# Modulated transformer block: two attention kinds, long convolution, gated feed-forward network

A Trainium2 kernel in Tile, and a series of changes to it. Each change is traced through the code, then its result is given.

The kernel computes one block on 512 tokens: modulation, a long convolution beside two kinds of attention, an output projection with a residual, and a gated feed-forward network. In the projections and the feed-forward network each float32 matmul operand is split into a high and a low `F32R` part, and `mm3` adds three products of those parts into PSUM. Their weights stream in by `dma`, are split by ScalarE, VectorE and GpSimd, and pass through pools whose tags have fixed slot counts. From attention to the feed-forward loop, PSUM is shared by tags `y` (1 slot), `t` (3 slots) and `s` (2 slots of 1024 columns). The framework derives waits from the tile accesses, and `tc.manual_schedule` keeps the named engines in code order in the attention and projection stretches.

## The inputs

The reference program's inputs, by name, type and shape:

~~~text
x: float32 [1, 512, 1024]
c: float32 [1, 1024]
ctx: float32 [1, 256, 1024]
c_ctx: float32 [1024]
norm1_g: float32 [1, 1024]
norm2_g: float32 [1, 1024]
w_mod: float32 [1, 1024, 6144]
b_mod: float32 [1, 6144]
w_in: float32 [1, 1024, 2816]
qn_a: float32 [1, 64]
kn_a: float32 [1, 64]
qn_d: float32 [1, 64]
kn_d: float32 [1, 64]
lam_q1: float32 [1, 64]
lam_k1: float32 [1, 64]
lam_q2: float32 [1, 64]
lam_k2: float32 [1, 64]
hy_conv_w: float32 [1, 3, 768]
hy_conv_b: float32 [1, 768]
hy_fw1: float32 [1, 33, 64]
hy_fb1: float32 [1, 64]
hy_fw2: float32 [1, 64, 64]
hy_fb2: float32 [1, 64]
hy_fw3: float32 [1, 64, 1024]
hy_fb3: float32 [1, 1024]
hy_freq: float32 [1, 64]
hy_bias: float32 [1, 2, 256]
g_out: float32 [1, 1024]
w_out: float32 [1, 1024, 1024]
w_up: float32 [1, 1024, 5632]
ffn_conv_w: float32 [1, 3, 2816]
ffn_conv_b: float32 [1, 2816]
w_down: float32 [1, 2816, 1024]
~~~

## The kernel

This version passes the check below. Parts that the changes do not touch are left out, as marked.

~~~python
import math
import numpy as np
import concourse.bass as bass
import concourse.tile as tile
from concourse import mybir
F32 = mybir.dt.float32
F32R = mybir.dt.float32r
AF = mybir.ActivationFunctionType
ALU = mybir.AluOpType
AX = mybir.AxisListType
PSUM = bass.MemoryType.PSUM
NOSYNC = mybir.DependencyInfo(mybir.DependencyClass.NoSync, mybir.DependencyReason.DATA)
P = 128
POOL_COMBINE = lambda tt: True
WO_LO = "ppppvvvv"
D_C, D_T, D_V = 1, 3, 5
LATE = 16
UP_AT, UP_AHEAD, UP_NEXT = 4, 5, 5
UP_LAG = 2
ROT = 2
FD = 1
PREP_AT, VA_AT, HY_AT = (0, 4, 7, 12, 17), 13, (2, 3)
MOD2 = (0, 0, 1, 1, 2, 2, 2, 2, 2, 2, 2, 2, 2, 2, 2, 1)
WO_AT = (24, 26, 28)
TAIL = (2, 0, 0, 0, 0, 0, 7, 0, 0, 2)
EVAC_A = lambda c, hh: True
D = 1024
T = 512
TC = 256
NK = D // P
FF = 2816
NFF = FF // P
EPS = 1e-6
LAM_INIT = 0.8 - 0.6 * math.exp(-0.3 * 0)
QK_SCALE = 64 ** -0.5
C_C, C_CC, C_N1, C_N2, C_HW, C_HB, C_GO, C_BM, C_FB1, C_FB2, C_FREQ, C_LAM, C_BS, NCOL = (
    0, 8, 16, 24, 32, 50, 56, 64, 96, 97, 98, 99, 103, 119)
def block_kernel(tc, x, ctxt, small, ffs, wmod1, wmod2, whyd, wqkvd, woutd, wupd, wdownd,
                 fw1d, fw2d, fw3d, hbiasd, gains, identd, zTd, decayd, dftd, coefd, roped, out, dbg=None):
    nc = tc.nc
    V, S, G, T_ = nc.vector, nc.scalar, nc.gpsimd, nc.tensor
    dma = nc.sync.dma_start
    def pool(name, bufs=1, side="left", space=None):
        kw = dict(name=name, bufs=bufs, reuse_waits="tile")
        if space is not None:
            kw["space"] = space
        else:
            kw["side"] = side
        cm = tc.tile_pool(**kw)
        p = cm.__enter__()
        p_close[id(p)] = cm
        return p
    p_close = {}
    def close(p):
        p_close.pop(id(p)).__exit__(None, None, None)
    def f(ap):
        return ap.bitcast(F32)
    def hi_of(dst, src, eng):
        if eng == "a":
            return S.copy(dst, src)
        elif eng == "v":
            V.tensor_copy(dst, src)
        else:
            G.tensor_scalar(dst, src, 1.0, 0.0, ALU.mult, ALU.add)
    def lo_of(dst, src, hi, eng):
        e = V if eng == "v" else G
        return e.tensor_tensor(dst, src, f(hi), ALU.subtract)
    def mm3(o, ah, al, bh, bl, start, stop):
        i0 = T_.matmul(o, ah, bh, start=start, stop=False)
        T_.matmul(o, ah, bl, start=False, stop=False)
        return i0, T_.matmul(o, al, bh, start=False, stop=stop)
    class Bank:
        def __init__(self, tile_):
            self.t, self.last = tile_, None
        def mm3(self, o, ah, al, bh, bl, stop):
            i0, i1 = mm3(o, ah, al, bh, bl, self.last is None, stop)
            if self.last is not None:
                tc.add_manual_dep(i0.ins, self.last.ins.name, NOSYNC, reason="order in the bank")
            self.last = i1
# ... lines 80 to 86 left out
    def pa(name):
        return psB.tile([P, 512], F32, tag="a", bufs=3, name=name)
    def pt(name):
        return psB.tile([P, 512], F32, tag="t", bufs=3, name=name)
    def pp(name):
        return psB.tile([P, 512], F32, tag="p", bufs=2, name=name)
    def big(name, shape=(P, 1024)):
        t = tmp.tile([P, 1024], F32, tag="b", bufs=4, name=name)
        return t
    class Stream:
        def __init__(self, pl, units, heng, leng, rb=3, hb=2, tag="w", rpl=None):
            self.pl, self.units, self.heng, self.leng = pl, units, heng, leng
            self.rb, self.hb, self.tag = rb, hb, tag
            self.rpl, self.rtag = (rpl, "wr") if rpl is not None else (pl, tag + "r")
            self.raw, self.split = {}, {}
        def load(self, i):
            if i < len(self.units) and i not in self.raw:
                r = self.rpl.tile([P, 1024], F32, tag=self.rtag, bufs=self.rb, name=f"{self.tag}r{i}")
                dma(r, self.units[i])
                self.raw[i] = r
        def prep(self, i):
            if i < len(self.units) and i not in self.split:
                self.load(i)
                r = self.raw[i]
                h = self.pl.tile([P, 1024], F32R, tag=self.tag + "h", bufs=self.hb, name=f"{self.tag}h{i}")
                l = self.pl.tile([P, 1024], F32R, tag=self.tag + "l", bufs=self.hb, name=f"{self.tag}l{i}")
                hi_of(h, r, self.heng(i))
                lo_of(l, r, h, self.leng(i))
                self.split[i] = (h, l)
        def get(self, i, ahead=None):
            a = self.hb if ahead is None else ahead
            for j in range(i, i + a):
                self.prep(j)
            for j in range(i + a, i + a + self.rb - 1):
                self.load(j)
            return self.split[i]
    fil = pool("fil", side="right")
    fil1 = pool("fil1", side="right")
    smA = fil1.tile([NCOL, P], F32, name="smA")
    dma(smA, small)
    ident = cst.tile([P, P], F32, name="ident")
    dma(ident, identd)
    zT = fil1.tile([33, T], F32, name="zT")
    dma(zT, zTd)
    fw1 = fil1.tile([33, 64], F32, name="fw1")
    dma(fw1, fw1d)
    rowt = [fil.tile([2, 512], F32, tag="rows", bufs=1, name=f"rows{n}") for n in range(3)]
    mraw = {}
    def mod1_load(*units):
        for i in units:
            mraw[i] = raw1.tile([P, 1024], F32, tag="r", bufs=7, name=f"mraw{i}")
            ins = dma(mraw[i], wmod1[i])
        return ins
    def mod1_spare(i, pl, nm, shape):
        r = pl.tile(shape, F32, tag=nm, bufs=1, name=f"mraw{i}")
        r2 = r.rearrange("p a c -> p (a c)")
        for j in range(r2.shape[1] // 1024):
            mraw[i + j] = r2[:, j * 1024:(j + 1) * 1024]
            dma(mraw[i + j], wmod1[i + j])
    mod1_load(4)
    fw2 = fil1.tile([P, 64], F32, name="fw2")
# ... lines 148 to 150 left out
    fw3 = fil1.tile([65, 1024], F32, name="fw3")
    dma(fw3, fw3d)
    mod1_load(6)
    decay = fil1.tile([P, 4, 256], F32, name="decay")
    dma(decay, decayd.rearrange("(a p) c -> p a c", p=P))
    hbias = fil.tile([1, 512], F32, name="hbias")
# ... lines 157 to 159 left out
    ones = cst.tile([P, P], F32, name="ones")
    V.memset(ones, 1.0)
    epsc = cst.tile([P, 1], F32, name="epsc")
    V.memset(epsc, EPS)
    mhalf = cst.tile([P, 64], F32, name="mhalf")
    V.memset(mhalf, -0.5)
    def rstd_of(o, ss, n, k):
        G.tensor_scalar(o, ss, 1.0 / n, EPS, ALU.mult, ALU.add)
        G.tensor_tensor(o, o, mhalf[:, :k], ALU.pow)
    cols = cst.tile([P, NCOL], F32, name="cols")
# ... lines 170 to 172 left out
    sv = cst.tile([P, 16], F32, name="sv")
    S.activation(sv, cols[:, C_C:C_C + 16], AF.Silu)
    scol = cst.tile([P, 8, 2], F32, name="scol")
    for v in range(2):
        V.tensor_copy(scol[:, :, v], sv[:, 8 * v:8 * v + 8])
    TWO_PI = 2.0 * math.pi
# ... lines 179 to 181 left out
    MAGIC = 1.5 * 2.0 ** 23
    PI_LO = 3.1415925
    def ftmp(name):
        return fil.tile([P, 512], F32, tag="tmp", bufs=9, name=name)
    def sin_layer(dst, ps, bcol, name):
        ar, kk = ftmp(name + "a")[:, :256], ftmp(name + "k")[:, :256]
        V.tensor_scalar(ar, ps, cols[:, bcol:bcol + 1], cols[:, C_FREQ:C_FREQ + 1], ALU.add, ALU.mult)
        V.tensor_scalar(kk, ar, 1.0 / TWO_PI, MAGIC, ALU.mult, ALU.add)
        V.tensor_scalar(kk, kk, -MAGIC, None, ALU.add)
        for cw in (CW1, CW2, CW3):
            V.scalar_tensor_tensor(ar, kk, -cw, ar, ALU.mult, ALU.add)
        ins = V.tensor_scalar(ar, ar, PI_LO, -PI_LO, ALU.min, ALU.max)
        for o, i in dst:
            S.activation(o, ar[i], AF.Sin)
        return ins
    mps = pp("modc")
    def mod1_columns(n):
        for i in range(4):
            c = 8 + 8 * n + 2 * i
            T_.matmul(mps[:, c:c + 2], rowt[n][:, i * P:(i + 1) * P], ident[0:2, 0:2], start=True, stop=True)
    def mod1_steps():
        for n in range(3):
            t0 = pt(f"mod{n}")
            for k in range(8):
                w = mraw[4 + 4 * n + k // 2]
                T_.matmul(t0[0:2], scol[:, k], w[:, (k % 2) * 512:(k % 2 + 1) * 512], start=k == 0, stop=k == 7)
                if k == 1 and n:
                    mod1_columns(n - 1)
                if k == 7:
                    S.copy(rowt[n], t0[0:2])
                yield
    macc = [raw1.tile([P, 512], F32, name=f"mac{v}") for v in range(2)]
    def shift_step(u):
        for k in (2 * u, 2 * u + 1):
            r = mraw[u][:, (k % 2) * 512:(k % 2 + 1) * 512]
            for v in range(2):
                w = sv[:, 8 * v + k:8 * v + k + 1]
                if k == 0:
                    V.tensor_scalar(macc[v], r, w, None, ALU.mult)
                else:
                    ins = V.scalar_tensor_tensor(macc[v], r, w, macc[v], ALU.mult, ALU.add)
        return ins
    def shift_sums():
        for i in range(4):
            for v in range(2):
                T_.matmul(mps[:, 2 * i + v:2 * i + v + 1], macc[v][:, i * P:(i + 1) * P], ones[:, 0:1],
                          start=True, stop=True)
    mod1_run = mod1_steps()
    def mod1(n):
        for _ in range(n):
            next(mod1_run, None)
    dft = {}
    names = ("ce", "se", "co", "so", "ceT", "seT")
    def load_dft(g):
        pl, tg, bf = (raw1, "r", 7) if g < 2 else (wp, "wr", 3)
        stage = pl.tile([P, 1024], F32, tag=tg, bufs=bf, name=f"dft_{g}")
        st = stage.rearrange("p (m a f) -> p m a f", m=2, a=2)
        dma(st, dftd[2 * g:2 * g + 2].rearrange("m (a p) f -> p m a f", p=P))
        h = dfp.tile([P, 2, 2, 256], F32R, name=f"dfh{g}")
        l = dfp.tile([P, 2, 2, 256], F32R, name=f"dfl{g}")
        hi_of(h, st, "a")
        lo_of(l, st, h, "p")
        for j in range(2):
            dft[names[2 * g + j]] = (h[:, j], l[:, j])
    ss = cst.tile([P, 6], F32, name="ss1")
    sx = cst.tile([P, 2, 6], F32, name="sx1")
    rs = cst.tile([P, 6], F32, name="rs1")
    xn = {}
    def normalise(a):
        xo = big(f"xo{a}")
        dma(xo, x[a * P:(a + 1) * P, :] if a < 4 else ctxt[(a - 4) * P:(a - 3) * P, :])
        for j in range(2):
            junk = ftmp(f"xs{a}{j}") if a < 4 else hm_of(f"xs{a}{j}")
            S.activation(junk, xo[:, j * 512:(j + 1) * 512], AF.Square, accum_out=sx[:, j, a:a + 1])
        G.tensor_tensor(ss[:, a:a + 1], sx[:, 0, a:a + 1], sx[:, 1, a:a + 1], ALU.add)
        rstd_of(rs[:, a:a + 1], ss[:, a:a + 1], D, 1)
        G.tensor_scalar(xo, xo, rs[:, a:a + 1], 0.0, ALU.mult, ALU.add)
        xn[a] = xo
    A14 = dfp.tile([P, 5, 512], F32, name="A14")
    A2 = dfp.tile([P, 4, 512], F32, name="A2")
    coef = dfp.tile([P, 4, 6], F32, name="coef")
    rn = dfp.tile([P, 512], F32, name="rn")
    last = [None] * 6
    fold = {"s": {}, "d": {}}
    def fold_of(kind, i):
        src = sd[:, :, "sd".index(kind)]
        for nm, op, e in (("p", ALU.add, V), ("m", ALU.subtract, G if i else V)):
            o = ftmp(f"fp{kind}{nm}{i}")
            e.tensor_tensor(o, src[:, i], src[:, i + 2], op)
            h = fop.tile([P, 512], F32R, tag=f"fh{nm}{i}", bufs=1, name=f"fh{kind}{nm}{i}")
            l = fop.tile([P, 512], F32R, tag=f"fl{nm}{i}", bufs=1, name=f"fl{kind}{nm}{i}")
            last[0] = hi_of(h, o, "a")
            last[1] = lo_of(l, o, h, "v" if kind == "s" or nm == "p" else "p")
            fold[kind][nm, i] = (h, l)
    def transform(o, mat, m, src, parts=(1, 0)):
        mh, ml = dft[mat]
        for i in parts:
            h, l = src(i)
            mm3(o, mh[:, i, m * P:(m + 1) * P], ml[:, i, m * P:(m + 1) * P], h, l, i == 1, i == 0)
# ... lines 281 to 318 left out
    h1 = fil1.tile([P, 256], F32, name="h1")
    sin_layer([(h1, slice(0, P))], t0[:, :256], C_FB1, "s1")
    mod1(2)
    h2 = fil1.tile([65, T], F32, name="h2")
# ... lines 323 to 336 left out
    sd = fil.tile([P, 4, 2, 512], F32, name="sd")
    hf0 = fil.tile([P, 512], F32, name="hf0")
# ... lines 339 to 355 left out
    def filter_norm(n):
        T_.matmul(l1, ones, hsum[aorder[n]], start=n == 0, stop=n == 3)
# ... lines 358 to 377 left out
    nrm = fil.tile([P, 512], F32, name="nrm")
# ... lines 379 to 404 left out
    modc = cst.tile([P, 16, 2], F32, name="modc")
    mv = mps[:, :32].rearrange("p (i v) -> p i v", v=2)
    V.tensor_tensor(modc, mv, cols[:, C_BS:C_BS + 16].unsqueeze(2).broadcast_to([P, 16, 2]), ALU.add)
    gs1 = cst.tile([P, 2, 8], F32, name="gs1")
# ... lines 409 to 412 left out
    hTh = hTp.tile([P, NK, T], F32R, name="hTh")
    hTl = hTp.tile([P, NK, T], F32R, name="hTl")
    hm_of = lambda name: tmp.tile([P, 512], F32, tag="hm", bufs=2, name=name)
# ... lines 416 to 427 left out
    cTh = cTp.tile([P, NK, TC], F32R, name="cTh")
    cTl = cTp.tile([P, NK, TC], F32R, name="cTl")
    hyp = pool("hyp", side="right")
    yhn = qk.tile([P, 4, 256], F32, tag="yhn", bufs=1, name="yhn")
    pmh = hyp.tile([P, 4, 256], F32R, tag="pmh", bufs=1, name="pmh1")
    pml = hyp.tile([P, 4, 256], F32R, tag="pml", bufs=1, name="pml1")
    xg = [hyp.tile([P, 4, 256], F32, name=f"xg{i}") for i in range(2)]
# ... lines 435 to 437 left out
    for u in range(6):
# ... lines 439 to 446 left out
        ut = hyp.tile([P, T], F32, tag="ut", bufs=2, name=f"ut{u}")
# ... lines 448 to 451 left out
        fo = hyp.tile([P, T], F32, tag="fo", bufs=1, name=f"ufo{u}")
# ... lines 453 to 475 left out
    def conv(order, pmh, pml):
        oc = slice(order * 256, (order + 1) * 256)
        PM = {"P": Bank(pp(f"P{order}")), "M": Bank(pp(f"M{order}"))}
        for mt in range(4):
# ... lines 480 to 486 left out
            t1 = hyp.tile([P, 2, 256], F32, tag="t1", bufs=2, name=f"t1{order}{mt}")
            t2 = hyp.tile([P, 2, 256], F32, tag="t2", bufs=2, name=f"t2{order}{mt}")
# ... lines 489 to 492 left out
            yh_ = hyp.tile([P, 2, 256], F32R, tag="yh", bufs=2, name=f"yh{order}{mt}")
            yl_ = hyp.tile([P, 2, 256], F32R, tag="yl", bufs=2, name=f"yl{order}{mt}")
# ... lines 495 to 502 left out
        ms = hyp.tile([P, 512], F32, tag="t1", bufs=2, name=f"ms{order}")
# ... lines 504 to 506 left out
        for a, op, e in ((0, ALU.add, V), (2, ALU.subtract, G)):
            t = hyp.tile([P, 512], F32, tag="t2", bufs=2, name=f"pm{order}{a}")
# ... lines 509 to 512 left out
    pmh2 = hyp.tile([P, 4, 256], F32R, tag="pmh", bufs=1, name="pmh2")
    pml2 = hyp.tile([P, 4, 256], F32R, tag="pml", bufs=1, name="pml2")
    fl = lambda t, a: t[:, a:a + 2].rearrange("p a c -> p (a c)")
    for a, op in ((0, ALU.add), (2, ALU.subtract)):
        t = hyp.tile([P, 512], F32, tag="t2", bufs=2, name=f"zf{a}")
# ... lines 518 to 521 left out
    ssh = cst.tile([P, 4], F32, name="ssh")
    for a in range(4):
        t = hyp.tile([P, 512], F32, tag="t1", bufs=2, name=f"yhsq{a}")
        S.activation(t[:, :256], yhn[:, a], AF.Square, accum_out=ssh[:, a:a + 1])
    rsh = cst.tile([P, 4], F32, name="rsh")
# ... lines 527 to 534 left out
    qd = qk.tile([P, 4, 512], F32, tag="qd", bufs=1, name="qd")
    qa = qk.tile([P, 4, 256], F32, tag="qa", bufs=1, name="qa")
    kd = [vy.tile([P, 6, 256], F32, tag=f"kd{i}", bufs=1, name=f"kd{i}") for i in range(2)]
    ka = vy.tile([P, 6, P], F32, name="ka")
    gbc = tmp.tile([P, 4, 64], F32, name="gbc")
    for i in range(4):
        dma(gbc[:, i, :], gains[i:i + 1, :].broadcast_to([P, 64]))
    rope = tmp.tile([P, 2, 4, 64], F32, name="rope")
    dma(rope, roped.rearrange("s (a p) d -> p s a d", p=P))
    def tables(i):
        a = tmp.tile([P, 4, 64], F32, tag="cg", bufs=2, name=f"cg{i}")
        b = tmp.tile([P, 4, 64], F32, tag="sg", bufs=2, name=f"sg{i}")
        gb = gbc[:, i:i + 1, :].broadcast_to([P, 4, 64])
        with tc.issue_after(hT_end[1].ins):
            G.tensor_tensor(a, rope[:, 0], gb, ALU.mult)
            G.tensor_tensor(b, rope[:, 1], gb, ALU.mult)
        return a, b
    QADD = G
    def y_tile(name):
        return yp.tile([P, 2, T], F32R, tag="y", bufs=8, name=name)
    def rows_of(t, n):
        return t.rearrange("p a c -> p (a c)")[:, :n]
    def stack_q(name, tiles, ps, early, res):
# ... lines 558 to 562 left out
        else:
            qhl = att.tile([P, 2, T], F32R, tag="qhl", bufs=1, name="qhl" + name)
            qs = att.tile([P, 2, T], F32R, tag="qs", bufs=2, name="qs" + name)
# ... lines 566 to 575 left out
    def stack_k(name, tiles, ps, early, res):
        if early:
            kh, kl, *ks = (rows_of(y_tile(f"{n}{name}"), 768) for n in ("kh", "kl", "ks0", "ks1"))
        else:
            kh = att.tile([P, 768], F32R, tag="kh", bufs=1, name="kh" + name)
            kl = att.tile([P, 768], F32R, tag="kl", bufs=2, name="kl" + name)
            ks = att.tile([P, 2, 768], F32R, tag="ks", bufs=2, name="ks" + name)
            ks = [ks[:, 0], ks[:, 1]]
        for half in range(2):
# ... lines 585 to 591 left out
            if half:
                for j in range(2):
                    for half in range(2):
                        dma(f(ks[j][64 * half:64 * half + 64]), f(kh[64 * j:64 * j + 64]))
                res["k"] = ks, kl
            yield
    jobs = [("d", h) for h in range(4)] + [("a", b) for b in range(2)]
    prepared = [{} for _ in jobs]
    def prepare(i, ps, early=False):
        kind, h = jobs[i]
        if kind == "d":
            yield from stack_q(f"d{h}", lambda tt: qd[:, tt, h * P:(h + 1) * P], ps, early, prepared[i])
            yield from stack_k(f"d{h}", lambda kt: kd[h // 2][:, kt, (h % 2) * P:(h % 2 + 1) * P], ps, early, prepared[i])
        else:
            yield from stack_q(f"a{h}", lambda tt: qa[:, tt, h * P:(h + 1) * P], ps, early, prepared[i])
            if h == 0:
                yield from stack_k("a", lambda kt: ka[:, kt], ps, early, prepared[i])
            else:
                prepared[i]["k"] = prepared[i - 1]["k"]
    nlam = cst.tile([P, 1], F32, name="nlam")
    lp = cst.tile([P, 4], F32, name="lp")
# ... lines 613 to 623 left out
    mcol = cst.tile([P, 4, 8], F32, name="mcol")
    m2s = {"n": 0, "pl": m2, "end": 3 * NK}
    def mod2_step():
        if "due" in m2s:
            m2s.pop("due")()
        n = m2s["n"]
        if n == m2s["end"]:
            return
        m2s["n"] = n + 1
        g, k = n // NK, n % NK
        r = m2s["pl"].tile([P, D], F32, tag="mr", bufs=2, name=f"mraw{g}{k}")
        dma(r, wmod2[g, k])
        if k == 0:
            m2s["a"] = m2s["pl"].tile([P, D], F32, tag="ma", bufs=1, name=f"macc{g}")
            V.tensor_scalar(m2s["a"], r, sv[:, 0:1], None, ALU.mult)
        else:
            V.scalar_tensor_tensor(m2s["a"], r, sv[:, k:k + 1], m2s["a"], ALU.mult, ALU.add)
        if k == NK - 1:
            def due(a=m2s["a"]):
                t0 = m2s["ps"](f"mc{g}")
                for i in range(NK):
                    T_.matmul(t0[:, 2 * i:2 * i + 2], a[:, i * P:(i + 1) * P], ones[:, 0:2], start=True, stop=True)
                V.tensor_tensor(mcol[:, g], t0[:, 0:16:2], cols[:, C_BM + 8 * g:C_BM + 8 * g + 8], ALU.add)
            m2s["due"] = due
    m2s["ps"] = pt
    corder0 = (0, 1, 4, 2, 3, 5, 6, 7)
    squ = Stream(wp, [wqkvd[2 * c_ + u] for c_ in corder0 for u in range(2)], lambda i: "a", lambda i: "v")
    corder = (0, 1, 4, 2, 3, 5, 6, 7)
    tabs = {}
    for ci, ch in enumerate(corder):
        kv = ch in (2, 3, 5, 6, 7)
        banks = [pa(f"q{ch}L0"), pa(f"q{ch}L1")] + ([pa(f"q{ch}C")] if kv else [])
        banks = [Bank(t) for t in banks]
        if ci == 6:
            for _ in prepare(0, pt, True):
                pass
        for u in range(2):
            for _ in range(MOD2[2 * ci + u]):
                mod2_step()
            wh, wl = squ.get(2 * ci + u)
            wh, wl = (w.rearrange("p (k c) -> p k c", k=4) for w in (wh, wl))
            for b, bank in enumerate(banks):
                th, tl = (hTh, hTl) if b < 2 else (cTh, cTl)
                for j in range(2):
                    tt = (2 * b + j) if b < 2 else j
                    sl = slice(tt * P, (tt + 1) * P)
                    for kk in range(4):
                        k = 4 * u + kk
                        bank.mm3(bank.t[:, j * 256:(j + 1) * 256], th[:, k, sl], tl[:, k, sl], wh[:, kk], wl[:, kk],
                                 j == 1 and k == NK - 1)
        for b, bank in enumerate(banks):
            bank = bank.t
# ... lines 676 to 679 left out
            if ch in (0, 1, 2, 3, 4, 5):
# ... lines 681 to 684 left out
                src = bv[:, :, :ngr, :]
                if ti not in tabs:
                    tabs[ti] = tables(ti)
                t512 = lambda nm: big(f"{nm}{ch}{b}")[:, :2 * ngr * 64].rearrange("p (j g d) -> p j g d", j=2, g=ngr)
                sq = t512("sq")
                S.activation(sq, src, AF.Square)
                s8 = tmp.tile([P, 2, ngr], F32, tag="s8", bufs=2, name=f"s8{ch}{b}")
                V.tensor_reduce(s8, sq, AX.X, ALU.add)
                r8 = tmp.tile([P, 2, ngr], F32, tag="r8", bufs=2, name=f"r8{ch}{b}")
                rstd_of(r8.rearrange("p j g -> p (j g)"), s8.rearrange("p j g -> p (j g)"), 64, 2 * ngr)
# ... lines 695 to 718 left out
            if ch == 5:
                if b == 0:
                    for i in range(2):
                        t = vy.tile([P, 6, P], F32, name=f"va{i}")
# ... lines 723 to 727 left out
            if ch >= 6:
                if b == 0:
                    Vt += [vy.tile([P, 6, P], F32, tag=f"vd{ch}{i}", bufs=1, name=f"vd{ch}{i}") for i in range(2)]
# ... lines 731 to 743 left out
    def ps_y(name):
        return psC.tile([P, 512], F32, tag="y", bufs=1, name=name)
    def ps_t(name):
        return psC.tile([P, 512], F32, tag="t", bufs=3, name=name)
    def ps_s(name):
        return psC.tile([P, 1024], F32, tag="s", bufs=2, name=name)
    def scores(name, qs, ks, kl, j, tt):
        s = ps_s("s" + name)
        ql = qs[:, j, tt * P:(tt + 1) * P]
        hr = slice(64 * j, 64 * j + 64)
        for c0, c1 in ((0, 512), (512, 768)):
            T_.matmul(s[:, c0:c1], ql, ks[j][:, c0:c1], start=True, stop=False)
            T_.matmul(s[:, c0:c1], qs[hr, j, tt * P:(tt + 1) * P], kl[hr, c0:c1], start=False, stop=True)
        return s
    def exp_of(name, s, stat):
        mx = att.tile([P, 1], F32, tag="mx", bufs=4, name="mx" + name)
        V.tensor_reduce(mx, s[:, :768], AX.X, ALU.max, negate=True)
        p_ = att.tile([P, 768], F32, tag="p", bufs=8, name="p" + name)
        S.activation(p_, s[:, :768], AF.Exp, bias=mx, scale=1.0, accum_out=stat)
        return p_
    va_split = []
    def split_va():
        for j in range(2):
            t = vy.tile([P, 2, 6, P], F32R, tag=f"kd{j}", bufs=1, name=f"vas{j}")
            hi_of(t[:, 0], Vt[j], "a")
            yield
            lo_of(t[:, 1], Vt[j], t[:, 0], "p")
            va_split.append(t)
            yield
    def at_tiles(m, kind, name):
        at = att.tile([P, 6, 256], F32R if kind == "a" else F32, tag="at", bufs=3, name="at" + name)
        if kind == "d":
            return at, None
        return at, [vy.tile([P, 3, 256], F32R, tag=f"vd{6 + m % 2}{i}", bufs=1, name=f"al{i}{name}") for i in range(2)]
    def natural(name, ysb):
        t0 = ps_t("yn" + name)
        for tt in range(4):
            T_.transpose(t0[:, tt * P:(tt + 1) * P], ysb[:, tt * P:(tt + 1) * P], ident)
        return t0
    def y3(name):
        return att.tile([P, 512], F32, tag="y3", bufs=3, name=name)
    Y = [None] * 8
    def y_out(slot, name, yn, rev=False):
        t0 = ps_t("yT" + name)
        for tt in range(4):
            T_.transpose(t0[:, tt * P:(tt + 1) * P], yn(tt), ident)
        yt = y_tile(f"Y{slot}")
        gc = cols[:, C_GO + slot:C_GO + slot + 1]
        parts = ((slice(0, 256), yt[:, 0, :256], yt[:, 1, :256]),
                 (slice(256, 512), yt[:, 0, 256:][:, ::-1], yt[:, 1, 256:][:, ::-1])) if rev else \
            ((slice(0, 512), yt[:, 0], yt[:, 1]),)
        for sl, h, l in parts:
            S.activation(h, t0[:, sl], AF.Copy, scale=gc)
        yield
        for sl, h, l in parts:
            V.scalar_tensor_tensor(l, t0[:, sl], gc, f(h), ALU.mult, ALU.subtract)
        Y[slot] = yt
        yield
    def finish_d(h, yps, rr):
        ysb = y3(f"ysbd{h}")
        S.copy(ysb, yps)
        for _ in range(FD):
            yield
        yn0 = natural(f"d{h}", ysb)
        yn, sq = y3(f"ynd{h}"), y3(f"ysqd{h}")
        S.copy(yn, yn0)
        S.activation(sq, yn, AF.Square)
        yield
        v4 = lambda t: t.rearrange("p (a d) -> p a d", a=4)
        s4 = att.tile([P, 3, 4], F32, tag="s4", bufs=2, name=f"s4d{h}")
        V.tensor_reduce(s4[:, 0], v4(sq), AX.X, ALU.add)
        V.tensor_tensor(s4[:, 1], rr[:, :, 0], rr[:, :, 0], ALU.mult)
        V.tensor_tensor(s4[:, 0], s4[:, 0], s4[:, 1], ALU.mult)
        rstd_of(s4[:, 2], s4[:, 0], P, 4)
        yield
        yield
        V.scalar_tensor_tensor(s4[:, 2], s4[:, 2], 1.0 - LAM_INIT, rr[:, :, 0], ALU.mult, ALU.mult)
        V.tensor_tensor(v4(yn), v4(yn), s4[:, 2].unsqueeze(2).broadcast_to([P, 4, P]), ALU.mult)
        yield
        yield from y_out(4 + h, f"d{h}", lambda tt: yn[:, tt * P:(tt + 1) * P])
    sta = att.tile([P, 4, 4], F32, name="sta")
    rra = att.tile([P, 4, 4], F32, name="rra")
    sa = att.tile([P, 3, 4], F32, name="sa")
    yna = {}
    def finish_a(b, yps):
        V.reciprocal(rra[:, :, 2 * b:2 * b + 2], sta[:, :, 2 * b:2 * b + 2])
        ysb = y3(f"ysba{b}")
        S.copy(ysb, yps)
        yield
        yn0 = natural(f"a{b}", ysb)
        yield
        yn = att.tile([P, 4, 2, 64], F32, name=f"yna{b}")
        V.tensor_tensor(yn, yn0.rearrange("p (a j d) -> p a j d", a=4, j=2),
                        rra[:, :, 2 * b:2 * b + 2].unsqueeze(3).broadcast_to([P, 4, 2, 64]), ALU.mult)
        yield
        sq = y3(f"ysqa{b}").rearrange("p (a c) -> p a c", a=4)
        S.activation(sq, yn.rearrange("p a j d -> p a (j d)"), AF.Square)
        yield
        V.tensor_reduce(sa[:, b], sq, AX.X, ALU.add)
        yna[b] = yn
        if b == 1:
            V.tensor_tensor(sa[:, 0], sa[:, 0], sa[:, 1], ALU.add)
            rstd_of(sa[:, 2], sa[:, 0], 256, 4)
            yield
            yield
            for b_ in range(2):
                yv = yna[b_].rearrange("p a j d -> p a (j d)")
                V.tensor_tensor(yv, yv, sa[:, 2].unsqueeze(2).broadcast_to([P, 4, P]), ALU.mult)
                yield
                yield from y_out(b_, f"a{b_}", lambda tt: yv[:, tt])
    steps = []
    for i, (kind, h) in enumerate(jobs):
# ... lines 856 to 860 left out
    def front(n, jj):
        i, kind, h, tt, j = steps[n]
        qs, (ks, kl) = prepared[i]["q"], prepared[i]["k"]
        nm = f"{kind}{h}{tt}{j}{jj}"
        if kind == "a":
            if jj:
                return lambda: []
            s = scores(nm, qs, ks, kl, j, tt)
            return lambda: [exp_of(nm, s, sta[:, tt, 2 * h + j:2 * h + j + 1])]
        if tt == 0 and jj == 0:
            state["st", i] = att.tile([P, 4, 2], F32, tag="st", bufs=2, name=f"std{h}")
            state["rr", i] = att.tile([P, 4, 2], F32, tag="rr", bufs=3, name=f"rrd{h}")
# ... lines 873 to 875 left out
    def combine(n, pj):
# ... lines 877 to 882 left out
        ml = att.tile([P, 1], F32, tag="ml", bufs=4, name=f"ml{nm}")
# ... lines 884 to 889 left out
    def transposes(n, p_, hh):
# ... lines 891 to 895 left out
        sl = slice((tt % 2) * P, (tt % 2 + 1) * P)
        t0 = ps_t("T" + nm)
        for i in range(3):
            T_.transpose(t0[:, i * P:(i + 1) * P], p_[:, (3 * hh + i) * P:(3 * hh + i + 1) * P], ident)
# ... lines 900 to 904 left out
    def values(n):
        i, kind, h, tt, j = steps[n]
        hf_ = tt // 2
        at, al = state["at", n // 2]
        if ("y", i) not in state:
            state["y", i] = ps_y(f"y{kind}{h}")
        yps = state["y", i]
        o = yps[:, hf_ * 256:(hf_ + 1) * 256]
        for kt in range(3 * (tt % 2), 3 * (tt % 2) + 3):
            if kind == "d":
                T_.matmul(o, Vt[2 + h][:, kt], at[:, kt], start=kt == 0, stop=kt == 5)
            else:
                v = va_split[j]
                state["last"] = mm3(o, v[:, 0, kt], v[:, 1, kt], at[:, kt], al[kt // 3][:, kt % 3],
                                    j == 0 and kt == 0, j == 1 and kt == 5)[1]
        if tt % 2 and hf_ == 1 and j != 0:
            start(finish_d(h, yps, state["rr", i]) if kind == "d" else finish_a(h, yps))
    running = []
    later = []
    waiting = {}
    def start(g):
        running.append(g)
    def advance():
        for g in list(running):
            try:
                next(g)
            except StopIteration:
                running.remove(g)
    wo = {}
    po = {}
    korder = (4, 5, 6, 7, 2, 3, 0, 1)
    def wo_unit(n_):
        r = wp.tile([P, D], F32, tag="wr", bufs=3, name=f"or{n_}")
        dma(r, woutd[n_])
        if n_ in (2, 7):
            pl, tg, bf = wx, "x", 1
        elif n_ in (3, 4):
            pl, tg, bf = dp, "o", 2
        else:
            pl, tg, bf = wp, "w", 2
        h = pl.tile([P, D], F32R, tag=tg + "h", bufs=bf, name=f"oh{n_}")
        l = pl.tile([P, D], F32R, tag=tg + "l", bufs=bf, name=f"ol{n_}")
        hi_of(h, r, "a")
        lo_of(l, r, h, WO_LO[n_])
        wo[n_] = h.rearrange("p (k c) -> p k c", k=2), l.rearrange("p (k c) -> p k c", k=2)
    def po_of(tt, n):
        if (tt, n) not in po:
            if n:
                po[tt, n] = (ps_y, ps_t, ps_s, ps_y)[tt](f"o{tt}{n}")[:, :512]
            else:
                o = ps_s(f"o{tt}{n}")
                po[tt, n], po[tt + 1, n] = o[:, :512], o[:, 512:]
        return po[tt, n]
    def accumulate(tt, n, i0, i1):
        sl = slice(tt * P, (tt + 1) * P)
        for i in range(i0, i1):
            wh, wl = wo[4 * n + i // 2]
            y = Y[korder[i]]
            mm3(po_of(tt, n), y[:, 0, sl], y[:, 1, sl], wh[:, i % 2], wl[:, i % 2], i == 0, i == 7)
# ... lines 964 to 966 left out
    E_ = mybir.EngineType
    order = tc.manual_schedule(engines={E_.PE, E_.DVE, E_.Activation})
    order.__enter__()
    while n < len(steps) + D_V:
        if n in WO_AT:
            wo_unit(WO_AT.index(n))
        if n in PREP_AT:
            start(prepare(PREP_AT.index(n) + 1, ps_t))
        if n == VA_AT:
            start(split_va())
        if n in HY_AT:
            b = HY_AT.index(n)
            start(y_out(2 + b, f"h{b}", lambda tt, b=b: yhn[:, tt, b * P:(b + 1) * P], rev=True))
        late = n >= LATE
        if late:
# ... lines 982 to 1011 left out
    for cnt in TAIL:
        for tt, i in fill[:cnt]:
            accumulate(tt, 0, i, i + 1)
        del fill[:cnt]
        advance()
    while running:
        advance()
    for tt, i in fill:
        accumulate(tt, 0, i, i + 1)
    order.__exit__(None, None, None)
    gs2 = cst.tile([P, 8], F32, name="gs2")
# ... lines 1023 to 1026 left out
    h2p = pool("h2p")
    up_ = pool("up")
    dp = pool("dp")
    x1 = x1p.tile([P, 4, D], F32, name="x1")
    h2h = h2p.tile([P, NK, T], F32R, name="h2h")
    h2l = h2p.tile([P, NK, T], F32R, name="h2l")
# ... lines 1033 to 1036 left out
    mrow = x1p.tile([P, D], F32, name="mrow")
    def spread(i, pst):
        for n in range(2):
            t0 = pst(f"mr{i}{n}")
            for k in range(4):
                src = mcol[:, 3 * i, 4 * n + k:4 * n + k + 1].broadcast_to([P, P])
                T_.transpose(t0[:, k * P:(k + 1) * P], src, ident)
            S.copy(mrow[:, n * 512:(n + 1) * 512], t0)
    spread(0, ps_t)
    ss2 = cst.tile([P, 3, 4], F32, name="ss2")
    rs2 = cst.tile([P, 4], F32, name="rs2")
    xn2 = {}
    def project(tt, n):
        o, ns = po_of(tt, n), slice(n * 512, (n + 1) * 512)
        t = dp.tile([P, 512], F32, tag="ot", bufs=2, name=f"ot{tt}{n}")
        V.tensor_tensor(t, o, mrow[:, ns], ALU.mult)
        V.tensor_tensor(x1[:, tt, ns], x1[:, tt, ns], t, ALU.add)
        S.activation(t, x1[:, tt, ns], AF.Square, accum_out=ss2[:, n, tt:tt + 1])
        if n:
            V.tensor_tensor(ss2[:, 2, tt:tt + 1], ss2[:, 0, tt:tt + 1], ss2[:, 1, tt:tt + 1], ALU.add)
            rstd_of(rs2[:, tt:tt + 1], ss2[:, 2, tt:tt + 1], D, 1)
    def normalise(pair):
        for tt in (2 * pair, 2 * pair + 1):
            xo = dp.tile([P, D], F32, tag="xo2", bufs=2, name=f"xo2{tt}")
            S.activation(xo[:, :512], x1[:, tt, :512], AF.Copy, scale=rs2[:, tt:tt + 1])
            V.tensor_scalar(xo[:, 512:], x1[:, tt, 512:], rs2[:, tt:tt + 1], None, ALU.mult)
            xn2[tt] = xo
    def modulate2(pair, k):
        hs = slice(pair * 256, pair * 256 + 256)
        t0 = ps_t(f"xT2{pair}{k}")[:, :256]
        for j in range(2):
            T_.transpose(t0[:, j * P:(j + 1) * P], xn2[2 * pair + j][:, k * P:(k + 1) * P], ident)
        hm = dp.tile([P, 256], F32, tag="hm2", bufs=2, name=f"hm2{pair}{k}")
        V.tensor_scalar(hm, t0, gs2[:, k:k + 1], mcol[:, 1, k:k + 1], ALU.mult, ALU.add)
        hi_of(h2h[:, k, hs], hm, "a")
        lo_of(h2l[:, k, hs], hm, h2h[:, k, hs], "v")
    HB = 4
    su = Stream(up_, [wupd[i] for i in range(2 * NFF)], lambda i: "a", lambda i: "p" if i < 4 else "v", rb=3, hb=HB, tag="u", rpl=wp)
    def pair_of(i):
        if i > 1 and i % 2 == 0:
            return ps_t(f"ua{i}"), ps_t(f"uv{i}")
        t = ps_s(f"u{i}")
        return t[:, :512], t[:, 512:]
    def up(i, w_, o, sl, ks=range(NK)):
        wh, wl = (w.rearrange("p (k c) -> p k c", k=NK) for w in su.get(2 * i + w_, 3))
        for k in ks:
            mm3(o[:, sl], wh[:, k], wl[:, k], h2h[:, k, sl], h2l[:, k, sl], k == 0, k == NK - 1)
    order = tc.manual_schedule(engines={E_.PE})
    order.__enter__()
    for tt in range(0, 4, 2):
        accumulate(tt, 0, 6, 8)
        accumulate(tt + 1, 0, 6, 8)
        project(tt, 0)
        project(tt + 1, 0)
    for tt in range(3):
        accumulate(tt, 1, 0, 8)
        project(tt, 1)
    halves = {0: pair_of(0)}
    normalise(0)
    k2 = 0
    for i in range(8):
        accumulate(3, 1, i, i + 1)
        if i >= UP_AT:
            modulate2(0, k2)
            k2 += 1
    project(3, 1)
    halves[1] = pair_of(1)
    for pair in range(2):
        hs = slice(pair * 256, pair * 256 + 256)
        k3 = 0
        for k in range(NK):
            while k2 < min(k + UP_AHEAD, NK):
                modulate2(pair, k2)
                k2 += 1
            for i in range(2):
                ks = (k,) if i == 0 or k > UP_LAG else () if k < UP_LAG else range(UP_LAG + 1)
                for w_ in range(2):
                    up(i, w_, halves[i][w_], hs, ks)
            if pair == 0 and k >= UP_NEXT:
                if not k3:
                    normalise(1)
                modulate2(1, k3)
                k3 += 1
        k2 = k3
    order.__exit__(None, None, None)
    close(dp)
# ... lines 1123 to 1126 left out
    smB = ep.tile([88, P], F32, name="smB")
    dma(smB, ffs)
    fcol = ep.tile([P, 88], F32, name="fcol")
    gT = ep.tile([P, NFF, T], F32, name="gT")
    t0 = ps_y("smBT")
    T_.transpose(t0[:, :88], smB, ident[:88, :88])
    V.tensor_copy(fcol, t0[:, :88])
    m2s["pl"], m2s["ps"], m2s["end"] = ep, ps_y, 4 * NK
    for i in range(NFF):
        if 2 <= i < 20 and i % 2 == 0:
            mod2_step()
        if i == 20:
            spread(1, ps_y)
        oa, ov = halves[i] if i < 2 else pair_of(i)
        if i >= 2:
            for w_, o in enumerate((oa, ov)):
                up(i, w_, o, slice(0, T))
        wc = lambda j: fcol[:, 22 * j + i:22 * j + i + 1]
        t = ep.tile([P, T], F32, tag="ga", bufs=2, name=f"ga{i}")
# ... lines 1146 to 1148 left out
        ge = ep.tile([P, T], F32, tag="ge", bufs=2, name=f"ge{i}")
        S.activation(ge, t, AF.Gelu_apprx_tanh)
        V.tensor_tensor(gT[:, i], ge, ov, ALU.mult)
    close(psC)
    psF = pool("psF", space=PSUM)
    acc = [psF.tile([P, 512], F32, name=f"dn{i}") for i in range(8)]
    acc = [acc[(i + ROT) % 8] for i in range(8)]
    sd = Stream(up_, [wdownd[i] for i in range(NFF)], lambda i: "a", lambda i: "v", rb=3, hb=HB, tag="u", rpl=wp)
    gs = {}
    def gsplit(k):
        if k not in gs:
            gh = ep.tile([P, T], F32R, tag="gh", bufs=HB, name=f"gh{k}")
            gl = ep.tile([P, T], F32R, tag="gl", bufs=HB, name=f"gl{k}")
            hi_of(gh, gT[:, k], "a")
            lo_of(gl, gT[:, k], gh, "v")
            gs[k] = (gh, gl)
        return gs[k]
    def down(k, tt, n):
        wh, wl = sd.get(k, 3 if k < NFF - 4 else 1)
        gh, gl = gsplit(k)
        sl = slice(tt * P, (tt + 1) * P)
        ns = slice(n * 512, (n + 1) * 512)
        mm3(acc[2 * tt + n], gh[:, sl], gl[:, sl], wh[:, ns], wl[:, ns], k == 0, k == NFF - 1)
    LAST = 4
    for tts in (range(3), range(3, 4)):
        for k in range(2):
            for tt in tts:
                for n in range(2):
                    down(k, tt, n)
    for k in range(2, NFF - LAST):
        for tt in range(4):
            for n in range(2):
                down(k, tt, n)
    for k in range(NFF - LAST, NFF):
        sd.get(k, 1)
        gsplit(k)
    for tt in range(4):
        for n in range(2):
            for k in range(NFF - LAST, NFF):
                down(k, tt, n)
            ns = slice(n * 512, (n + 1) * 512)
            t = ep.tile([P, T], F32, tag="ga", bufs=2, name=f"fo{tt}{n}")
            V.tensor_tensor(t, acc[2 * tt + n], mrow[:, ns], ALU.mult)
            V.tensor_tensor(x1[:, tt, ns], x1[:, tt, ns], t, ALU.add)
            dma(out[tt * P:(tt + 1) * P, ns], x1[:, tt, ns])
# ... lines 1194 to 1200 left out
def _lay_out(i):
    sq = lambda n: np.asarray(i[n], np.float32)[0]
    c = np.ascontiguousarray
    x = np.asarray(i["x"], np.float32)[0]
    ctxt = np.asarray(i["ctx"], np.float32)[0]
    w_mod, b_mod = sq("w_mod"), sq("b_mod")
    w_in, w_out, g_out = sq("w_in"), sq("w_out"), sq("g_out")
    pad = lambda v: np.concatenate([v, np.zeros(128 - v.shape[0], np.float32)])[None]
    twice = lambda v: np.concatenate([v, v])[None]
    hp = np.concatenate([np.arange(h * 64, h * 64 + 64) for h in (0, 2, 1, 3)])
    op = np.concatenate([hp, np.arange(256, 1024)])
    small = np.concatenate([
        np.asarray(i["c"], np.float32).reshape(8, 128), np.asarray(i["c_ctx"], np.float32).reshape(8, 128),
        sq("norm1_g").reshape(8, 128), sq("norm2_g").reshape(8, 128),
        sq("hy_conv_w").reshape(18, 128), sq("hy_conv_b").reshape(6, 128),
        g_out[op].reshape(8, 128), b_mod[2048:].reshape(32, 128),
        twice(sq("hy_fb1")), twice(sq("hy_fb2")), twice(sq("hy_freq")),
        pad(sq("lam_q1")), pad(sq("lam_k1")), pad(sq("lam_q2")), pad(sq("lam_k2")),
        b_mod[:2048].reshape(16, 128)])
    ffs = np.concatenate([sq("ffn_conv_w").reshape(66, 128), sq("ffn_conv_b").reshape(22, 128)])
    wmod1 = w_mod[:, :2048].reshape(4, 2, 128, 4, 512).transpose(3, 0, 2, 1, 4).reshape(16, 128, 1024)
    wmod2 = w_mod[:, 2048:].reshape(8, 128, 4, 1024).transpose(2, 0, 1, 3)
# ... lines 1223 to 1228 left out
    wout = wout.transpose(3, 0, 2, 1, 4).reshape(8, 128, 1024)
    wup = sq("w_up").reshape(8, 128, 2, 22, 128).transpose(3, 2, 1, 0, 4).reshape(44, 128, 1024)
    wdown = sq("w_down").reshape(22, 128, 1024)
    fw3 = np.concatenate([sq("hy_fw3"), sq("hy_fb3")[None]])
    gains = np.stack([sq("qn_a"), sq("kn_a"), sq("qn_d"), sq("kn_d")])
    arrs = [x, ctxt, small, ffs, wmod1, wmod2, why, qkv, wout, wup, wdown,
            sq("hy_fw1"), sq("hy_fw2"), fw3, sq("hy_bias").reshape(1, 512), gains]
    return [c(a) for a in arrs] + _constants()
def _constants():
# ... lines 1238 to 1262 left out
    cl = np.tile(np.arange(64, dtype=f4), 8)
# ... lines 1264 to 1269 left out
def kernel(**inputs):
# ... lines 1271 to 1274 left out
    for n, a in enumerate(_lay_out(inputs)):
        arrays[f"in{n}_dram"] = a
        args.append(nc.dram_tensor(f"in{n}_dram", a.shape, F32, kind="ExternalInput").ap())
    o = nc.dram_tensor("out_dram", (T, D), F32, kind="ExternalOutput").ap()
# ... lines 1279 to 1283 left out
~~~

## The check

Each version is built for the chip and then run in the instruction-level simulator with its race detector on. The run must end, and the outputs must be finite and agree with the reference within bounds. A version can fail by a data race (a PSUM bank conflict among them), a semaphore race, a deadlock, NaN or inf, wrong values, a read of memory that it has not written, or a refusal by the build. The simulator fills memory that was never written with NaN and refuses most reads of bytes that still belong to an earlier tile. Tile gives a tile its slot at its first write; tiles of one tag take their slots in the order in which the code first writes them, while other ready work may be reordered; a deadlock over slots is found when the kernel is built.

## Change 1, to the kernel above

~~~diff
--- before.py
+++ after.py
@@ -1083,11 +1083,9 @@
             mm3(o[:, sl], wh[:, k], wl[:, k], h2h[:, k, sl], h2l[:, k, sl], k == 0, k == NK - 1)
     order = tc.manual_schedule(engines={E_.PE})
     order.__enter__()
-    for tt in range(0, 4, 2):
+    for tt in range(4):
         accumulate(tt, 0, 6, 8)
-        accumulate(tt + 1, 0, 6, 8)
         project(tt, 0)
-        project(tt + 1, 0)
     for tt in range(3):
         accumulate(tt, 1, 0, 8)
         project(tt, 1)
~~~

The change regroups the loop that finishes the first column half of the output projection, so that `project(tt, 0)` follows `accumulate(tt, 0, 6, 8)` for each `tt` instead of for each pair. Two things are to be checked: whether `project(tt, 0)` reads a PSUM bank that the matmuls for `tt + 1` do not touch, and whether all eight terms of `po[tt, 0]` are accumulated before that read.

`po_of(tt, 0)` cuts one `[P, 1024]` float32 tile of tag `s` into `o[:, :512]` and `o[:, 512:]`. Each half is 512 × 4 = 2048 bytes, which the PSUM page of the Trainium skill gives as one whole bank. `project(0, 0)` reads the first bank while the six matmuls of `accumulate(1, 0, 6, 8)` write the second, and `tt` 2 and 3 share the other tile in the same manner. The read and the writes touch different banks.

Terms 6 and 7 are traced by `accumulate(tt, 0, 6, 8)` directly ahead of `project(tt, 0)` for the same `tt`. The terms from `fill` are traced before `order.__exit__(None, None, None)`, and the diff leaves those lines alone. `V.tensor_tensor(t, o, mrow[:, ns], ALU.mult)` reads what these matmuls wrote, so it waits for the last of them.

`project` puts nothing on PE. The PE order over `tt` stays 0, 1, 2, 3, and the two `ot` slots are still requested in that order.

Verdict: it passes the check.

Result: the version passed the check.

## Change 2, to the kernel above

~~~diff
--- before.py
+++ after.py
@@ -802,12 +802,11 @@
     def finish_d(h, yps, rr):
         ysb = y3(f"ysbd{h}")
         S.copy(ysb, yps)
-        for _ in range(FD):
-            yield
+        yield
         yn0 = natural(f"d{h}", ysb)
         yn, sq = y3(f"ynd{h}"), y3(f"ysqd{h}")
         S.copy(yn, yn0)
-        S.activation(sq, yn, AF.Square)
+        S.activation(sq, yn0, AF.Square)
         yield
         v4 = lambda t: t.rearrange("p (a d) -> p a d", a=4)
         s4 = att.tile([P, 3, 4], F32, tag="s4", bufs=2, name=f"s4d{h}")
~~~

The change makes the Square in `finish_d` read the PSUM tile `yn0` instead of its SBUF copy `yn`, and writes the `FD` loop as a single `yield`. Two things are to be checked: whether `sq` receives the same unscaled values from `yn0` as from `yn`, and whether `yn0` keeps its `ps_t` slot until both the copy and the Square have read it.

`natural` returns `t0`, a PSUM tile filled by four transposes, and `S.copy(yn, yn0)` moves it to SBUF, float32 to float32. The scaling of `yn` is a later in-place `V.tensor_tensor(v4(yn), v4(yn), ...)`, and no line of `finish_d` writes `yn0`. The Square therefore gets the same 512 unscaled values per partition. The PSUM page of the Trainium skill lets ScalarE read PSUM at any dtype. The scaling still follows the Square, because `s4[:, 2]` descends from `sq`.

A slot of `ps_t` (`bufs=3`) is released after every accessor of its tile, so here after the copy and the Square. Both run on ACT and stand on neighbouring lines, and ACT is in `tc.manual_schedule(engines={E_.PE, E_.DVE, E_.Activation})`, so no other ACT instruction of that region comes between them. `sq` requests its `y3` slot at the same point of that order, and that slot does not depend on `yn0`: of the three slots `yn` holds one, `ysb` is done once the transposes of `natural` have read it, and an older head's `yn` and `sq` had their last reads traced before this head's generator starts. `yn0` is complete before the copy starts. The slot returns one ACT instruction later. `FD` is 1, so the single `yield` advances the generator equally.

Verdict: it passes the check.

Result: the version passed the check.

## Change 3, to the kernel above

~~~diff
--- before.py
+++ after.py
@@ -949,8 +949,8 @@
         wo[n_] = h.rearrange("p (k c) -> p k c", k=2), l.rearrange("p (k c) -> p k c", k=2)
     def po_of(tt, n):
         if (tt, n) not in po:
-            if n:
-                po[tt, n] = (ps_y, ps_t, ps_s, ps_y)[tt](f"o{tt}{n}")[:, :512]
+            if (tt, n) in ((0, 1), (1, 1)):
+                po[tt, n] = (ps_y, ps_t)[tt](f"o{tt}{n}")
             else:
                 o = ps_s(f"o{tt}{n}")
                 po[tt, n], po[tt + 1, n] = o[:, :512], o[:, 512:]
~~~

The change gives the second-half accumulators `(2, 1)` and `(3, 1)` the two halves of one `ps_s` tile, where they had a `ps_s` tile and a `ps_y` tile. Two things are to be checked: whether every call of `po_of(3, 1)` finds the half that `po_of(2, 1)` stored, and whether `project(3, 1)` can release the shared slot before the `ps_s` tiles of `halves` need it.

The second half starts with `for tt in range(3):` and `accumulate(tt, 1, 0, 8)`. Keys `(0, 1)` and `(1, 1)` get `ps_y` and `ps_t`. At `tt` 2 the key is absent, so the `else` branch creates `o21` and stores both `po[2, 1]` and `po[3, 1]`. The calls `accumulate(3, 1, i, i + 1)` come after that loop and find the stored half. Each half is 2048 bytes, one bank, so `project(2, 1)` can read its bank while the other is written.

Tag `s` has 2 slots, first written in the order `o00`, `o20`, `o21`, `u0`, `u1`. `o21` follows `o00` after `project(0, 0)` and `project(1, 0)`. `u0`, first written at `k` 0, follows `o20`. `u1`, first written at `k` 2 through `UP_LAG`, follows `o21` after `project(3, 1)`.

That projection needs 8 × 3 = 24 matmuls, which precede every `up` in the manual PE order, then `mrow`, `x1` and an `ot` slot. None of these needs `halves`, and `modulate2` draws on `ps_t`. No wait runs backwards.

Verdict: it passes the check.

Result: the version passed the check.

## Change 4, on top of change 2

~~~diff
--- before.py
+++ after.py
@@ -15,12 +15,8 @@
 WO_LO = "ppppvvvv"
 D_C, D_T, D_V = 1, 3, 5
 LATE = 16
-UP_AT, UP_AHEAD, UP_NEXT = 4, 5, 5
+UP_AT, UP_AHEAD, UP_NEXT = 6, 3, 5
 UP_LAG = 2
-ROT = 2
-FD = 1
-PREP_AT, VA_AT, HY_AT = (0, 4, 7, 12, 17), 13, (2, 3)
-MOD2 = (0, 0, 1, 1, 2, 2, 2, 2, 2, 2, 2, 2, 2, 2, 2, 1)
 WO_AT = (24, 26, 28)
 TAIL = (2, 0, 0, 0, 0, 0, 7, 0, 0, 2)
 EVAC_A = lambda c, hh: True
@@ -650,6 +646,7 @@
     squ = Stream(wp, [wqkvd[2 * c_ + u] for c_ in corder0 for u in range(2)], lambda i: "a", lambda i: "v")
     corder = (0, 1, 4, 2, 3, 5, 6, 7)
     tabs = {}
+    MOD2 = (0, 0, 1, 2, 2, 3, 3, 1)
     for ci, ch in enumerate(corder):
         kv = ch in (2, 3, 5, 6, 7)
         banks = [pa(f"q{ch}L0"), pa(f"q{ch}L1")] + ([pa(f"q{ch}C")] if kv else [])
@@ -658,7 +655,7 @@
             for _ in prepare(0, pt, True):
                 pass
         for u in range(2):
-            for _ in range(MOD2[2 * ci + u]):
+            for _ in range(MOD2[ci]):
                 mod2_step()
             wh, wl = squ.get(2 * ci + u)
             wh, wl = (w.rearrange("p (k c) -> p k c", k=4) for w in (wh, wl))
@@ -948,8 +945,8 @@
         wo[n_] = h.rearrange("p (k c) -> p k c", k=2), l.rearrange("p (k c) -> p k c", k=2)
     def po_of(tt, n):
         if (tt, n) not in po:
-            if n:
-                po[tt, n] = (ps_y, ps_t, ps_s, ps_y)[tt](f"o{tt}{n}")[:, :512]
+            if (tt, n) in ((0, 1), (1, 1)):
+                po[tt, n] = (ps_y, ps_t)[tt](f"o{tt}{n}")
             else:
                 o = ps_s(f"o{tt}{n}")
                 po[tt, n], po[tt + 1, n] = o[:, :512], o[:, 512:]
@@ -969,12 +966,12 @@
     while n < len(steps) + D_V:
         if n in WO_AT:
             wo_unit(WO_AT.index(n))
-        if n in PREP_AT:
-            start(prepare(PREP_AT.index(n) + 1, ps_t))
-        if n == VA_AT:
+        if n in (0, 4, 8, 12, 18):
+            start(prepare((0, 4, 8, 12, 18).index(n) + 1, ps_t))
+        if n == 13:
             start(split_va())
-        if n in HY_AT:
-            b = HY_AT.index(n)
+        if n in (6, 7):
+            b = n - 6
             start(y_out(2 + b, f"h{b}", lambda tt, b=b: yhn[:, tt, b * P:(b + 1) * P], rev=True))
         late = n >= LATE
         if late:
@@ -1072,7 +1069,7 @@
     HB = 4
     su = Stream(up_, [wupd[i] for i in range(2 * NFF)], lambda i: "a", lambda i: "p" if i < 4 else "v", rb=3, hb=HB, tag="u", rpl=wp)
     def pair_of(i):
-        if i > 1 and i % 2 == 0:
+        if i % 2:
             return ps_t(f"ua{i}"), ps_t(f"uv{i}")
         t = ps_s(f"u{i}")
         return t[:, :512], t[:, 512:]
@@ -1082,11 +1079,9 @@
             mm3(o[:, sl], wh[:, k], wl[:, k], h2h[:, k, sl], h2l[:, k, sl], k == 0, k == NK - 1)
     order = tc.manual_schedule(engines={E_.PE})
     order.__enter__()
-    for tt in range(0, 4, 2):
+    for tt in range(4):
         accumulate(tt, 0, 6, 8)
-        accumulate(tt + 1, 0, 6, 8)
         project(tt, 0)
-        project(tt + 1, 0)
     for tt in range(3):
         accumulate(tt, 1, 0, 8)
         project(tt, 1)
@@ -1099,7 +1094,7 @@
             modulate2(0, k2)
             k2 += 1
     project(3, 1)
-    halves[1] = pair_of(1)
+    halves[1] = ps_t("ua1"), ps_y("uv1")
     for pair in range(2):
         hs = slice(pair * 256, pair * 256 + 256)
         k3 = 0
@@ -1108,9 +1103,8 @@
                 modulate2(pair, k2)
                 k2 += 1
             for i in range(2):
-                ks = (k,) if i == 0 or k > UP_LAG else () if k < UP_LAG else range(UP_LAG + 1)
                 for w_ in range(2):
-                    up(i, w_, halves[i][w_], hs, ks)
+                    up(i, w_, halves[i][w_], hs, (k,))
             if pair == 0 and k >= UP_NEXT:
                 if not k3:
                     normalise(1)
@@ -1151,7 +1145,6 @@
     close(psC)
     psF = pool("psF", space=PSUM)
     acc = [psF.tile([P, 512], F32, name=f"dn{i}") for i in range(8)]
-    acc = [acc[(i + ROT) % 8] for i in range(8)]
     sd = Stream(up_, [wdownd[i] for i in range(NFF)], lambda i: "a", lambda i: "v", rb=3, hb=HB, tag="u", rpl=wp)
     gs = {}
     def gsplit(k):
@@ -1169,12 +1162,7 @@
         ns = slice(n * 512, (n + 1) * 512)
         mm3(acc[2 * tt + n], gh[:, sl], gl[:, sl], wh[:, ns], wl[:, ns], k == 0, k == NFF - 1)
     LAST = 4
-    for tts in (range(3), range(3, 4)):
-        for k in range(2):
-            for tt in tts:
-                for n in range(2):
-                    down(k, tt, n)
-    for k in range(2, NFF - LAST):
+    for k in range(NFF - LAST):
         for tt in range(4):
             for n in range(2):
                 down(k, tt, n)
~~~

The change resets several schedule constants, pairs `(2, 1)` with `(3, 1)` in `ps_s`, drops `ROT` and the up-projection lag, and places `halves[1]` in `ps_t` and `ps_y`. Two things are to be checked: whether `smBT` can get the single `ps_y` slot after `uv1` without waiting on work that needs `fcol`, and whether the new `MOD2` completes `mcol[:, 2]` before `gs2` reads it.

`ps_y` hands out tag `y` with `bufs=1`. `uv1` is first written at `k` 0 of the first `pair`, by `up(i, w_, halves[i][w_], hs, (k,))` with `i` and `w_` both 1. The transpose into `smBT` stands later in the code, so `uv1` owns the slot first and keeps it until its last reader.

That reader is `V.tensor_tensor(gT[:, i], ge, ov, ALU.mult)` at `i` 1. It needs `ge1`, the Gelu of `ga1`, and `ga1` is formed with the weights that `wc` takes from `fcol`. `fcol` comes from `V.tensor_copy(fcol, t0[:, :88])`, which reads `smBT`. So `smBT` waits for `uv1`, `uv1` for the product, the product for `fcol`, and `fcol` for `smBT`: one slot and two tiles. `u0` in tag `s` and `ua1` in tag `t` stall on `fcol` too, and later pairs queue behind them.

`MOD2` makes 2 × 12 = 24 calls, equal to `3 * NK`, and leaves the last `due` stored for a following call. No `mcol` value lies on the circle, which already stops the build.

Verdict: it deadlocks.

Result: the version deadlocked.

~~~text
DeadlockException: Deadlock detected!
Tile smBT_5012 (needed by I-5013, InstMatmult from kernel.py::1125) is waiting for a slot of tag 'y' of pool 'psC' (bufs=1); all of that tag's slots are held by uv1_4663.
Tile u4_5173 (needed by I-5180, InstMatmult from kernel.py::65) is waiting for a slot of tag 's' of pool 'psC' (bufs=2); all of that tag's slots are held by u0_4610, u2_5033.
Tile ua5_5241 (needed by I-5249, InstMatmult from kernel.py::65) is waiting for a slot of tag 't' of pool 'psC' (bufs=3); all of that tag's slots are held by ua1_4662, ua3_5101, uv3_5102.
Tile uh12_5243 (needed by I-5245, InstTensorCopy from kernel.py::56) is waiting for a slot of tag 'uh' of pool 'up' (bufs=4); all of that tag's slots are held by uh10_5174, uh11_5204, uh8_5103, uh9_5133.
[cut]
~~~

## Change 5, on top of change 2

This one passes the check and is taken as given; later changes start from it.

~~~diff
--- before.py
+++ after.py
@@ -15,12 +15,8 @@
 WO_LO = "ppppvvvv"
 D_C, D_T, D_V = 1, 3, 5
 LATE = 16
-UP_AT, UP_AHEAD, UP_NEXT = 4, 5, 5
+UP_AT, UP_AHEAD, UP_NEXT = 6, 3, 5
 UP_LAG = 2
-ROT = 2
-FD = 1
-PREP_AT, VA_AT, HY_AT = (0, 4, 7, 12, 17), 13, (2, 3)
-MOD2 = (0, 0, 1, 1, 2, 2, 2, 2, 2, 2, 2, 2, 2, 2, 2, 1)
 WO_AT = (24, 26, 28)
 TAIL = (2, 0, 0, 0, 0, 0, 7, 0, 0, 2)
 EVAC_A = lambda c, hh: True
@@ -650,6 +646,7 @@
     squ = Stream(wp, [wqkvd[2 * c_ + u] for c_ in corder0 for u in range(2)], lambda i: "a", lambda i: "v")
     corder = (0, 1, 4, 2, 3, 5, 6, 7)
     tabs = {}
+    MOD2 = (0, 0, 1, 2, 2, 3, 3, 1)
     for ci, ch in enumerate(corder):
         kv = ch in (2, 3, 5, 6, 7)
         banks = [pa(f"q{ch}L0"), pa(f"q{ch}L1")] + ([pa(f"q{ch}C")] if kv else [])
@@ -658,7 +655,7 @@
             for _ in prepare(0, pt, True):
                 pass
         for u in range(2):
-            for _ in range(MOD2[2 * ci + u]):
+            for _ in range(MOD2[ci]):
                 mod2_step()
             wh, wl = squ.get(2 * ci + u)
             wh, wl = (w.rearrange("p (k c) -> p k c", k=4) for w in (wh, wl))
@@ -948,8 +945,8 @@
         wo[n_] = h.rearrange("p (k c) -> p k c", k=2), l.rearrange("p (k c) -> p k c", k=2)
     def po_of(tt, n):
         if (tt, n) not in po:
-            if n:
-                po[tt, n] = (ps_y, ps_t, ps_s, ps_y)[tt](f"o{tt}{n}")[:, :512]
+            if (tt, n) in ((0, 1), (1, 1)):
+                po[tt, n] = (ps_y, ps_t)[tt](f"o{tt}{n}")
             else:
                 o = ps_s(f"o{tt}{n}")
                 po[tt, n], po[tt + 1, n] = o[:, :512], o[:, 512:]
@@ -969,12 +966,12 @@
     while n < len(steps) + D_V:
         if n in WO_AT:
             wo_unit(WO_AT.index(n))
-        if n in PREP_AT:
-            start(prepare(PREP_AT.index(n) + 1, ps_t))
-        if n == VA_AT:
+        if n in (0, 4, 8, 12, 18):
+            start(prepare((0, 4, 8, 12, 18).index(n) + 1, ps_t))
+        if n == 13:
             start(split_va())
-        if n in HY_AT:
-            b = HY_AT.index(n)
+        if n in (6, 7):
+            b = n - 6
             start(y_out(2 + b, f"h{b}", lambda tt, b=b: yhn[:, tt, b * P:(b + 1) * P], rev=True))
         late = n >= LATE
         if late:
@@ -1072,7 +1069,7 @@
     HB = 4
     su = Stream(up_, [wupd[i] for i in range(2 * NFF)], lambda i: "a", lambda i: "p" if i < 4 else "v", rb=3, hb=HB, tag="u", rpl=wp)
     def pair_of(i):
-        if i > 1 and i % 2 == 0:
+        if i % 2:
             return ps_t(f"ua{i}"), ps_t(f"uv{i}")
         t = ps_s(f"u{i}")
         return t[:, :512], t[:, 512:]
@@ -1082,11 +1079,9 @@
             mm3(o[:, sl], wh[:, k], wl[:, k], h2h[:, k, sl], h2l[:, k, sl], k == 0, k == NK - 1)
     order = tc.manual_schedule(engines={E_.PE})
     order.__enter__()
-    for tt in range(0, 4, 2):
+    for tt in range(4):
         accumulate(tt, 0, 6, 8)
-        accumulate(tt + 1, 0, 6, 8)
         project(tt, 0)
-        project(tt + 1, 0)
     for tt in range(3):
         accumulate(tt, 1, 0, 8)
         project(tt, 1)
@@ -1099,7 +1094,7 @@
             modulate2(0, k2)
             k2 += 1
     project(3, 1)
-    halves[1] = pair_of(1)
+    halves[1] = pair_of(2)
     for pair in range(2):
         hs = slice(pair * 256, pair * 256 + 256)
         k3 = 0
@@ -1151,7 +1146,6 @@
     close(psC)
     psF = pool("psF", space=PSUM)
     acc = [psF.tile([P, 512], F32, name=f"dn{i}") for i in range(8)]
-    acc = [acc[(i + ROT) % 8] for i in range(8)]
     sd = Stream(up_, [wdownd[i] for i in range(NFF)], lambda i: "a", lambda i: "v", rb=3, hb=HB, tag="u", rpl=wp)
     gs = {}
     def gsplit(k):
@@ -1169,12 +1163,7 @@
         ns = slice(n * 512, (n + 1) * 512)
         mm3(acc[2 * tt + n], gh[:, sl], gl[:, sl], wh[:, ns], wl[:, ns], k == 0, k == NFF - 1)
     LAST = 4
-    for tts in (range(3), range(3, 4)):
-        for k in range(2):
-            for tt in tts:
-                for n in range(2):
-                    down(k, tt, n)
-    for k in range(2, NFF - LAST):
+    for k in range(NFF - LAST):
         for tt in range(4):
             for n in range(2):
                 down(k, tt, n)
~~~

## Change 6, on top of change 5

~~~diff
--- before.py
+++ after.py
@@ -16,7 +16,6 @@
 D_C, D_T, D_V = 1, 3, 5
 LATE = 16
 UP_AT, UP_AHEAD, UP_NEXT = 6, 3, 5
-UP_LAG = 2
 WO_AT = (24, 26, 28)
 TAIL = (2, 0, 0, 0, 0, 0, 7, 0, 0, 2)
 EVAC_A = lambda c, hh: True
@@ -1051,8 +1050,6 @@
         if n:
             V.tensor_tensor(ss2[:, 2, tt:tt + 1], ss2[:, 0, tt:tt + 1], ss2[:, 1, tt:tt + 1], ALU.add)
             rstd_of(rs2[:, tt:tt + 1], ss2[:, 2, tt:tt + 1], D, 1)
-    def normalise(pair):
-        for tt in (2 * pair, 2 * pair + 1):
             xo = dp.tile([P, D], F32, tag="xo2", bufs=2, name=f"xo2{tt}")
             S.activation(xo[:, :512], x1[:, tt, :512], AF.Copy, scale=rs2[:, tt:tt + 1])
             V.tensor_scalar(xo[:, 512:], x1[:, tt, 512:], rs2[:, tt:tt + 1], None, ALU.mult)
@@ -1082,11 +1079,12 @@
     for tt in range(4):
         accumulate(tt, 0, 6, 8)
         project(tt, 0)
+        if tt == 0:
+            spread(0, ps_t)
     for tt in range(3):
         accumulate(tt, 1, 0, 8)
         project(tt, 1)
     halves = {0: pair_of(0)}
-    normalise(0)
     k2 = 0
     for i in range(8):
         accumulate(3, 1, i, i + 1)
@@ -1094,7 +1092,7 @@
             modulate2(0, k2)
             k2 += 1
     project(3, 1)
-    halves[1] = pair_of(2)
+    halves[1] = ps_t("ua1"), ps_y("uv1")
     for pair in range(2):
         hs = slice(pair * 256, pair * 256 + 256)
         k3 = 0
@@ -1103,12 +1101,9 @@
                 modulate2(pair, k2)
                 k2 += 1
             for i in range(2):
-                ks = (k,) if i == 0 or k > UP_LAG else () if k < UP_LAG else range(UP_LAG + 1)
                 for w_ in range(2):
-                    up(i, w_, halves[i][w_], hs, ks)
+                    up(i, w_, halves[i][w_], hs, (k,))
             if pair == 0 and k >= UP_NEXT:
-                if not k3:
-                    normalise(1)
                 modulate2(1, k3)
                 k3 += 1
         k2 = k3
~~~

The change folds `normalise` into `project`, adds a second `spread(0, ps_t)`, removes `UP_LAG`, and places `halves[1]` in `ps_t` and `ps_y`. Two things are to be checked: whether the two `xo2` slots can pass from the first pair to the second without blocking `modulate2(0, k)`, and whether `uv1` can release the single `ps_y` slot without waiting on anything that depends on `smBT`.

`xo2` has 2 slots, and its tiles are now first written inside `project(tt, 1)`, in `tt` order. Those of `tt` 0 and 1 are freed once the transposes of all eight `modulate2(0, k)` have read them; those of `tt` 2 and 3 wait for that. Only PE is under `tc.manual_schedule(engines={E_.PE})`, and `project` puts nothing on PE, so ready ACT and DVE work can pass the waiting writes. `UP_AHEAD` brings `k2` to 8 at `k` 5, ahead of the first `modulate2(1, k3)`. The slots pass on. The added `spread(0, ps_t)` rewrites `mrow` with the same `mcol[:, 0]`.

`uv1` takes tag `y`, which has one slot. Its 2 × 8 × 3 = 48 matmuls precede `t0 = ps_y("smBT")` in the code, so it holds the slot when `smBT` asks. Its release needs the product at `i` 1, which needs `ge1`, hence `ga1`, hence the `fcol` columns behind `wc`. `fcol` is copied from `smBT`, and `smBT` waits for the slot of `uv1`. The circle is closed, and the build cannot place the tiles.

Verdict: it deadlocks.

Result: the version deadlocked.

~~~text
DeadlockException: Deadlock detected!
Tile smBT_5024 (needed by I-5025, InstMatmult from kernel.py::1121) is waiting for a slot of tag 'y' of pool 'psC' (bufs=1); all of that tag's slots are held by uv1_4681.
Tile u4_5185 (needed by I-5192, InstMatmult from kernel.py::64) is waiting for a slot of tag 's' of pool 'psC' (bufs=2); all of that tag's slots are held by u0_4631, u2_5045.
Tile ua5_5253 (needed by I-5261, InstMatmult from kernel.py::64) is waiting for a slot of tag 't' of pool 'psC' (bufs=3); all of that tag's slots are held by ua1_4680, ua3_5113, uv3_5114.
Tile uh12_5255 (needed by I-5257, InstTensorCopy from kernel.py::55) is waiting for a slot of tag 'uh' of pool 'up' (bufs=4); all of that tag's slots are held by uh10_5186, uh11_5216, uh8_5115, uh9_5145.
[cut]
~~~
